# A change to a kernel

A Trainium2 kernel in Tile. Each change is traced through the code before it is run; then its result is given, and at the end why.

## The inputs

From the reference program:

~~~python
D_MODEL = 1024
BATCH = 1
SEQ = 512
DEPTH = 1
DEC_BATCH = 1
DEC_SEQ = 2048
PAST_LEN = 128
N_HEADS = 8
QK_NOPE = 64
QK_ROPE = 32
V_DIM = 64
Q_RANK = 256
KV_RANK = 128
ATTN_W = N_HEADS * V_DIM
Q_BLOCK = 128
ROPE_THETA = 10000.0
SSM_W = D_MODEL // 2
SSM_GROUP = 16
SSM_GROUPS = SSM_W // SSM_GROUP
SSM_STATE = 64
N_DIR = 2
DT_MIN = 1e-3
DT_MAX = 1e-1
IN_W = Q_RANK + KV_RANK + QK_ROPE + SSM_W
MIX_W = ATTN_W + SSM_W
D_FF = 4 * D_MODEL
EPS = 1e-6
kernel_name = "hymba_s5_mla_encoder"
_first_inputs = setup_inputs
_narrow_inputs = setup_inputs
~~~

The reference program's inputs, by name, type and shape:

~~~text
x_prompt: float32 [1, 512, 1024]
x_sample: float32 [1, 2048, 1024]
norm1_g: float32 [1, 1024]
w_in: float32 [1, 1024, 928]
q_norm_g: float32 [1, 256]
w_uq: float32 [1, 256, 768]
kv_norm_g: float32 [1, 128]
w_ukv: float32 [1, 128, 1024]
lam_re: float32 [1, 2, 32, 64]
lam_im: float32 [1, 2, 32, 64]
log_dt: float32 [1, 2, 32]
b_re: float32 [1, 2, 32, 64, 16]
b_im: float32 [1, 2, 32, 64, 16]
c_re: float32 [1, 2, 32, 16, 64]
c_im: float32 [1, 2, 32, 16, 64]
d_skip: float32 [1, 512]
w_glu: float32 [1, 512, 512]
b_glu: float32 [1, 512]
attn_out_g: float32 [1, 512]
ssm_out_g: float32 [1, 512]
w_out: float32 [1, 1024, 1024]
norm2_g: float32 [1, 1024]
w_mlp1: float32 [1, 1024, 4096]
w_mlp2: float32 [1, 4096, 1024]
final_g: float32 [1024]
~~~

## The kernel

This version passes the check below. Parts that the changes do not touch are left out, as marked.

~~~python
from contextlib import ExitStack
import numpy as np
import concourse.bass as bass
import concourse.tile as tile
from concourse import mybir
F32 = mybir.dt.float32
F32R = mybir.dt.float32r
AF = mybir.ActivationFunctionType
ALU = mybir.AluOpType
AX = mybir.AxisListType
PSUM = bass.MemoryType.PSUM
D = 1024
TP, TS = 512, 2048
T = TP + TS
NB = T // 512
# ... lines 16 to 18 left out
SCALE = 1.0 / float(np.sqrt(96.0))
NJ = 322
FF = 4096
NG = 2
# ... lines 23 to 25 left out
WAIT = 14
DVE_SUM = (2, 4)
POOL_X = ()
GLU_AT = 20
GLU_LAG = 0.0
QB = 1
# ... lines 32 to 38 stand in the diff
QR = 2
E_STT = False
N2, N3 = 10, 6
K_AT = 2
S0, S1 = 5, 30
S0F = 9
# ... lines 45 to 64 left out
NW, NW2 = 4, 4
LP = 100
N2A = 2
QKV = [("k", 0), ("q", 4), ("v", 0), ("q", 5), ("k", 1), ("v", 1), ("q", 0), ("k", 2), ("v", 2), ("q", 1),
       ("k", 3), ("v", 3), ("q", 2), ("q", 3)]
UH = 10
# ... lines 71 to 76 stand in the diff
SPY = 1
MANUAL = (ENG.PE, ENG.Activation, ENG.DVE, ENG.Pool, ENG.SP)
def order(n):
    return np.arange(n).reshape(n // 8, 8).T.reshape(-1)
def result(gen):
    while True:
# ... lines 83 to 86 left out
def paced(state):
    while state:
# ... lines 89 to 96 left out
class Later:
# ... lines 98 to 101 left out
    def add(self, n, f):
        while len(self.due) < n:
            self.due.append([])
        self.due[n - 1].append(f)
    def step(self):
        for f in self.due.pop(0) if self.due else ():
            f()
class Weights:
# ... lines 110 to 112 left out
        self.raw, self.tiles = {}, {}
        self.n = [0, 0, 0]
        self.clock = self.used = 0
    def load(self, upto):
        while self.n[0] < min(upto, len(self.srcs)):
# ... lines 118 to 121 left out
    def cast(self, upto):
        while self.n[1] < min(upto, len(self.srcs)):
# ... lines 124 to 127 left out
            self.build.hi(wh, self.raw[i])
            self.tiles[i] = (wh, wl)
            self.n[1] += 1
    def rest(self, upto):
        while self.n[2] < min(upto, len(self.srcs)):
# ... lines 133 to 135 left out
            self.build.lo(wl, self.raw.pop(i), wh, self.srcs[i][1])
            self.n[2] += 1
    def tick(self):
        c = self.clock
        if c % 1 == 0:
            self.rest(int(c) + self.LO)
# ... lines 142 to 145 left out
    def take(self):
        self.rest(self.used + 1)
        self.used += 1
        return self.tiles.pop(self.used - 1)
class Build:
# ... lines 151 to 153 left out
    def dma(self, out, in_):
        self.nc.sync.dma_start(out=out, in_=in_)
    def hi(self, out, in_, **kw):
        self.nc.scalar.activation(out, in_, AF.Copy, **kw)
    def lo(self, out, in_, hi, eng=None):
        (eng or self.nc.vector).tensor_tensor(out, in_, hi.bitcast(F32), ALU.subtract)
    def mm3(self, ps, wh, wl, xh, xl, start=True, stop=True):
        mm = self.nc.tensor.matmul
        mm(ps, wh, xh, start=start, stop=False)
        mm(ps, wh, xl, start=False, stop=False)
        mm(ps, wl, xh, start=False, stop=stop)
    def pool(self, es, side, name, bufs, psum=False):
        kw = {"space": PSUM} if psum else {}
        return es.enter_context(self.tc.tile_pool(name=name, bufs=bufs, side=side, **kw))
# ... lines 168 to 181 left out
    def columns(self, sq, dim, ps_pool, sp, ptag, keep=None, by=None):
# ... lines 183 to 187 left out
        c = sp.tile([128, n], F32, tag="stcol", name="stcol") if keep is None else keep
# ... lines 189 to 206 left out
    def rstd(self, sq, dim, ps_pool, sp, ptag, keep=None, by=None):
        c = yield from self.columns(sq, dim, ps_pool, sp, ptag, keep, by)
        for _ in range(RS):
            yield
        return self.spread(c, ps_pool, ptag)
    def load_w(self, pool, raw_pool, name, nk, cols, step, gains=None, between=None):
        wh = pool.tile([128, nk, cols], F32R, name=name + "h")
        wl = pool.tile([128, nk, cols], F32R, name=name + "l")
        for k in range(0, nk, step):
            raw = raw_pool.tile([128, step, cols], F32, tag="wraw", name="wraw")
            self.dma(raw, self.i[name][:, k:k + step])
            if between is not None:
                between(k)
            if gains is None:
                self.hi(wh[:, k:k + step], raw)
                self.lo(wl[:, k:k + step], raw, wh[:, k:k + step])
                continue
            for j in range(step):
                g = gains[:, k + j:k + j + 1]
                self.hi(wh[:, k + j], raw[:, j], scale=g)
                self.nc.vector.scalar_tensor_tensor(wl[:, k + j], raw[:, j], g, wh[:, k + j].bitcast(F32),
                                                    ALU.mult, ALU.subtract)
        return wh, wl
    def ssum(self, x, n, sp, tag):
        nc = self.nc
        w = x.shape[-1]
        sq = sp.tile([128, n, w], F32, tag=tag, name=tag)
# ... lines 234 to 236 left out
        while m > 1:
# ... lines 238 to 240 left out
    def project_u(self, es):
        nc = self.nc
        S = "right"
        wp = self.pool(es, S, "uw", 1)
        rp = self.pool(es, S, "ur", UR)
# ... lines 246 to 248 left out
        sp = self.pool(es, S, "us", 1)
        pm = self.pool(es, S, "up", 6, True)
        pst = self.pool(es, S, "uq", 1, True)
        xh, xl = [], []
        def split_x(k):
            h_ = xp.tile([128, 512], F32R, tag="xh", name="xh")
            l_ = xp.tile([128, 512], F32R, tag="xl", name="xl")
            self.hi(h_, x[:, k])
            self.lo(l_, x[:, k], h_)
# ... lines 258 to 263 left out
        wh, wl = self.load_w(wp, rp, "w_u", 8, 512, 1, self.g1, first_x)
        yield 0.0
        for b in range(NB):
# ... lines 267 to 273 left out
            acc = sp.tile([128, 512], F32, tag="acc", name="acc", bufs=2)
            add = nc.vector if b in DVE_SUM else nc.gpsimd
            for k in range(8):
                sq = acc if k == 0 else sp.tile([128, 512], F32, tag="sq", name="sq", bufs=4)
# ... lines 278 to 280 left out
            r = result(self.rstd(acc, D, pst, sp, "stat", self.rsc[:, b]))
            rs = sp.tile([128, 512], F32, tag="rs", name="rs", bufs=2)
            nc.scalar.activation(rs, r, AF.Copy)
            self.dma(self.rs1[b:b + 1], rs[0:1])
            for ms in ((0, 1), (2, 3)):
                todo = [(m, pm.tile([128, 512], F32, tag="mm", name="mm")) for m in ms]
                for k in range(8):
                    for m, ps in todo:
                        c = slice(128 * m, 128 * m + 128)
                        self.mm3(ps, wh[:, k, c], wl[:, k, c], xh[k], xl[k], k == 0, k == 7)
# ... lines 291 to 302 left out
    def project_qkv(self, es):
        nc = self.nc
        S = "right"
        wp = self.pool(es, S, "qw", 1)
        sp = self.pool(es, S, "qs", 1)
        op = self.pool(es, S, "qo", QO)
        pm = self.pool(es, S, "qp", 3, True)
        rp = self.pool(es, S, "qr", QR)
        with ExitStack() as es_c:
            cp = self.pool(es_c, S, "cw", 1)
# ... lines 313 to 321 stand in the diff
                    for k in range(0, 8, 2):
                        x = xr.tile([128, 2, 256], F32, tag="x", name="x")
                        self.dma(x, self.i["xT"][:, k:k + 2, 256 * n:256 * n + 256])
                        xs[n] += [x[:, 0], x[:, 1]]
            def latents(b):
# ... lines 327 to 332 stand in the diff
                    for k in range(8):
                        h_ = xp.tile([128, 256], F32R, tag="xh", name="xh")
                        l_ = xp.tile([128, 256], F32R, tag="xl", name="xl")
                        self.hi(h_, x[k])
                        later.add(1, lambda k=k, h_=h_, l_=l_: self.lo(l_, x[k], h_))
                        xh.append(h_)
                        xl.append(l_)
                        later.step()
                        yield 0.4
                    later.step()
                    load_x(n + 1)
                    for m in (2, 0, 1, 3):
                        mm = 64 if m == 3 else 128
                        ps = pm.tile([128, 512], F32, tag="mm", name="mm")[0:mm, 0:256]
                        w_ = slice(128 * m, 128 * m + mm)
                        for k in range(8):
                            self.mm3(ps, wh[:, k, w_], wl[:, k, w_], xh[k], xl[k], k == 0, k == 7)
                            if k % 2:
# ... lines 351 to 361 stand in the diff
                                self.hi(d, ps)
                            else:
                                nc.vector.tensor_tensor(d, ps, rs[0:mm, t0:t0 + 256], ALU.mult)
                        later.add(2, out)
                while later:
                    later.step()
                    yield 0.4
            load_x(0)
# ... lines 370 to 382 stand in the diff
        def step(cost):
            later.step()
            return cost
        tok = slice(b * 512, (b + 1) * 512)
        cq_t = sp.tile([128, 512], F32, tag="cos", name="cos")
        sn_t = sp.tile([128, 512], F32, tag="sin", name="sin")
        sk_t = sp.tile([64, 512], F32, tag="sik", name="sik")
        self.dma(cq_t, self.i["cosT"][:, tok])
        self.dma(sn_t, self.i["sinT"][:, tok])
        self.dma(sk_t[32:64], self.i["sinK"][:, tok])
        tmp = lambda n: sp.tile([128, 512], F32, tag=f"r{n}", name=f"r{n}")
        sq = [tmp(n) for n in range(3)]
        for k in (2, 0, 1):
# ... lines 396 to 402 stand in the diff
                try:
                    next(r)
                except StopIteration as e:
                    r = e.value
# ... lines 407 to 423 stand in the diff
            via = turn[0] % PT == 0
            t = {}
            def first():
                t["o"] = o = op.tile(shape, F32R, tag="qk", name="qk")
                t["hl"] = h_, l_ = parts(o)
                t["x"] = ps
                if via:
                    t["x"] = op.tile([128, 512], F32, tag="ev", name="ev")
                    S.activation(t["x"], ps, AF.Copy)
                self.hi(h_, view(t["x"]))
            def second():
                self.lo(t["hl"][1], view(t["x"]), t["hl"][0], GP if via else V)
            later.add(EV, first)
            later.add(EV + 1, second)
            later.add(EV + 3, lambda: store(t["o"].bitcast(F32)))
        def put_rows(ps, store):
            put(ps, [128, 2, 512], lambda o: (o[:, 0], o[:, 1]), lambda x: x, store)
        kr = c[3]
        t1, t2 = tmp(0)[0:32], tmp(1)[0:32]
        ko = op.tile([32, 2, 512], F32R, tag="ro", name="kro", bufs=1)
        V.tensor_tensor(t1, kr[0:32], cq_t[0:32], ALU.mult)
        V.tensor_tensor(t2, kr[32:64], sk_t[32:64], ALU.mult)
        V.tensor_tensor(t1, t1, t2, ALU.add)
        later.add(1, lambda: self.hi(ko[:, 0], t1))
        later.add(2, lambda: self.lo(ko[:, 1], t1, ko[:, 0]))
        later.add(4, lambda: self.dma(self.Kr[b], ko.bitcast(F32)))
        yield step(1.2)
        rp_ = []
# ... lines 452 to 468 stand in the diff
                    c_, s_ = tmp(2 * m - 8), tmp(2 * m - 7)
                    later.add(EV, lambda c_=c_, ps=ps: V.tensor_tensor(c_, ps, cq_t, ALU.mult))
                    later.add(EV, lambda s_=s_, ps=ps: V.tensor_tensor(s_, ps, sn_t, ALU.mult))
                    rp_.append((c_, s_))
                    if m == 5:
# ... lines 474 to 476 left out
                        def rope(r_, x):
                            o = op.tile([128, 2, 512], F32R, tag="ro", name="qr", bufs=1)
                            self.hi(o[:, 0], x)
                            later.add(2, lambda: self.lo(o[:, 1], x, o[:, 0], GP))
# ... lines 481 to 483 left out
            yield step(1.1)
            yield step(1.1)
        while later:
            yield step(0.8)
# ... lines 488 to 496 left out
    def ssm_prep(self, kp, tp):
        nc = self.nc
        V, S = nc.vector, nc.scalar
        def t32(name, pool=tp, n=32):
            return pool.tile([128, n], F32, name=name)
# ... lines 502 to 509 stand in the diff
        V.tensor_tensor(zi, lim, dt, ALU.mult)
        S.activation(er, zr, AF.Exp)
        q, r = t32("q"), t32("r")
        V.tensor_scalar(q, zi, float(1 / (2 * np.pi)), 12582912.0, ALU.mult, ALU.add)
        V.tensor_scalar(q, q, 12582912.0, None, ALU.subtract)
        c1 = 6.28125
        c2 = float(np.float32(np.round((2 * np.pi - c1) * 2 ** 21) / 2 ** 21))
        c3 = float(np.float32(2 * np.pi - c1 - c2))
# ... lines 518 to 521 left out
        sn, cs = t32("sn"), t32("cs")
        S.activation(sn, r, AF.Sin)
        S.activation(cs, r, AF.Sin, scale=0.5)
# ... lines 525 to 533 left out
        while w < 8:
            bc = lambda c: P[:, c, :, w:w + 1].to_broadcast([128, 32, w])
            sl = slice(1, w + 1)
            dl = slice(w + 1, 2 * w + 1)
# ... lines 538 to 540 left out
        e8 = tp.tile([128, 2, 32], F32, name="e8")
        ca, sa = cs, sn
        for s in range(3):
            t1 = t32("sqa")
            dst_c, dst_s = (e8[:, 0], e8[:, 1]) if s == 2 else (t32(f"c{s}"), t32(f"s{s}"))
# ... lines 546 to 561 left out
        bc = lambda c: e8[:, c].unsqueeze(2).to_broadcast([128, 32, 8])
# ... lines 563 to 565 left out
        den, am = t32("den"), t32("am")
# ... lines 567 to 585 left out
        for d in range(2):
            ds = slice(64 * d, 64 * d + 64)
            V.tensor_copy(self.Cz[ds, 0, :, d], C[ds, 0])
            V.tensor_scalar(self.Cz[ds, 1, :, d], C[ds, 1], -1.0, None, ALU.mult)
        self.Dc = kp.tile([128, 32], F32, name="Dc")
        self.dma(self.Dc, self.i["Dm"])
        self.mask = kp.tile([128, NJ], F32, name="mask")
        self.dma(self.mask, self.i["mask"])
        self.Es = kp.tile([128, 2, 32, ES], F32, name="Es")
# ... lines 595 to 602 stand in the diff
        while w < 512:
            if w < ES:
                bc = lambda c: st_[:, c].unsqueeze(2).to_broadcast([128, 32, w])
                self.cmul(E[:, 0, :, w:2 * w], E[:, 1, :, w:2 * w], E[:, 0, :, 0:w], E[:, 1, :, 0:w],
                          bc(0), bc(1), (te[:, 0, :, 0:w], te[:, 1, :, 0:w]), (V, nc.gpsimd))
            else:
                n = EW.index(w)
                V.tensor_copy(self.Ek[:, n, 0:2], st_)
                V.tensor_scalar(self.Ek[:, n, 2], st_[:, 1], -1.0, None, ALU.mult)
            t1, nx = t32("sqe"), tp.tile([128, 2, 32], F32, tag="nx", name="nx")
            V.tensor_tensor(t1, st_[:, 1], st_[:, 1], ALU.mult)
            V.tensor_tensor(nx[:, 0], st_[:, 0], st_[:, 0], ALU.mult)
            V.tensor_tensor(nx[:, 0], nx[:, 0], t1, ALU.subtract)
            V.scalar_tensor_tensor(nx[:, 1], st_[:, 0], 2.0, st_[:, 1], ALU.mult, ALU.mult)
            V.tensor_copy(st_, nx)
            w *= 2
            yield
    def ssm(self, es):
        tc, nc = self.tc, self.nc
        V, S, GP, PE = nc.vector, nc.scalar, nc.gpsimd, nc.tensor
        L = "left"
        bp = self.pool(es, L, "sb", 1)
        wp = self.pool(es, L, "sw", 2)
        gp = self.pool(es, L, "sg", 2)
        ps_y = self.pool(es, L, "spy", 1, True)
        Ub = [bp.tile([128, NJ], F32, name=f"U{n}") for n in range(2)]
# ... lines 629 to 631 left out
        def prep(gb):
            gs = slice(NG * gb, NG * gb + NG)
# ... lines 634 to 636 left out
            flat = lambda x: x.rearrange("p c g t h -> p c g (t h)")
# ... lines 638 to 657 left out
            def kernel_rows():
                Mf = flat(t["M"])
                t["kw"] = kw = ps_y.tile([128, NG, 2, 16], F32, tag="y", name="kw")
                for g in range(NG):
                    gg = NG * gb + g
                    z = kw[0:16, g, 1]
                    PE.matmul(kw[:, g], Mf[:, 0, g], self.Cz[:, 0, gg], start=True, stop=False)
                    for c in range(2):
                        PE.matmul(z, Mf[:, c, g, 112:128], self.Cz[:, c, gg, 0], start=False, stop=False)
                    PE.matmul(z, self.ident[:, 0:16], t["dd"][:, g], start=False, stop=False)
                    PE.matmul(kw[:, g], Mf[:, 1, g], self.Cz[:, 1, gg], start=False, stop=True)
# ... lines 669 to 672 left out
            def store():
# ... lines 674 to 677 left out
            def spread():
                t["T"] = wp.tile([128, NG, 128], F32, tag="T", name="T")
# ... lines 680 to 682 left out
            def turn():
                t["tr"] = ps_y.tile([128, 2, NG, 128], F32, tag="y", name="tr")
                for c in range(2):
                    for g in range(NG):
                        PE.transpose(t["tr"][:, c, g], flat(t["M"])[:, c, g], self.ident)
            def turned():
                t["Mt"] = wp.tile([128, 2, NG, 128], F32, tag="Mt", name="Mt")
                self.hi(t["Mt"], t["tr"])
            t["C"] = C = bp.tile([128, 2, NG, 16], F32, tag=f"C{gb % 2}", name="C")
            m = products("M", bp, self.pin, (self.bb[:, 0, gs], self.bb[:, 1, gs]), ALU.subtract, ALU.add)
            o = products("O", wp, self.pout, (C[:, 0], C[:, 1]), ALU.subtract, ALU.add)
            stages = [(-5 + n, f) for n, f in enumerate(m)] + [(1.5, skip)]
            stages += [(4, kernel_rows), (6, rows_out), (8, store), (12, spread), (14, turn), (16, turned)]
            stages += [(2.5 + 1.2 * n, f) for n, f in enumerate(o)]
            return t, sorted(stages, key=lambda s: s[0])
        def group(gg, t):
            g = gg % NG
            m_, g8 = gg // 8, gg % 8
            U = Ub[gg % 2]
            s = {}
            def load():
                src = self.uT[m_][16 * g8:16 * g8 + 16].rearrange("h t j -> t h j")
                self.dma(U[:, 0:64], src[:, :, 0:64])
                self.dma(U[:, 65:321], src[:, :, 64:320])
            def start():
                s["E"] = gp.tile([128, 3, NJ], F32, tag="E", name="E")
                S.activation(s["E"][:, 0:2, 0:ES], self.Es[:, :, gg], AF.Copy)
            def scaled(n):
                w = EW[n]
                k = min(w, NJ - w)
# ... lines 713 to 715 left out
                S.activation(te[:, 1, 0, 0:k], E[:, 1, 0:k], AF.Copy, scale=en)
                S.activation(te[:, 1, 1, 0:k], E[:, 0, 0:k], AF.Copy, scale=ei)
                S.activation(te[:, 0, :, 0:k], E[:, 0:2, 0:k], AF.Copy, scale=er)
            def doubled(n):
                w = EW[n]
                k = min(w, NJ - w)
                GP.tensor_tensor(s["E"][:, 0:2, w:w + k], s["te"][:, 0, :, 0:k], s["te"][:, 1, :, 0:k], ALU.add)
            def rest():
                S.activation(s["E"][:, 2], s["E"][:, 1], AF.Copy, scale=-1.0)
            def decay():
                s["dec"] = gp.tile([128, NJ], F32, tag="dec", name="dec")
                S.activation(s["dec"], self.mask, AF.Copy, scale=self.r8[:, gg:gg + 1])
# ... lines 728 to 734 stand in the diff
                Sv, E, r, x = s["S"][:, :, 0:NJ], s["E"], s["r"], s["x"]
# ... lines 736 to 763 stand in the diff
                    PE.matmul(yp, O[:, 1 - c, g], x[:, 1 - c], start=False, stop=c == 1)
            def gelu():
                s["ge"] = gp.tile([128, NJ], F32, tag="ge", name="ge")
                S.activation(s["ge"], s["y"], AF.Gelu_apprx_tanh)
            def store():
                self.dma(self.gT[m_][16 * g8:16 * g8 + 16].rearrange("h t j -> t h j"), s["ge"])
            flat = lambda x: x.rearrange("p c g t h -> p c g (t h)")
            stages = [(-8, load), (-10, start)]
# ... lines 772 to 779 stand in the diff
        for _, f in first:
            f()
        yield "u0"
        ps_s = self.pool(es, L, "sps", 1, True)
        events = []
        for gb in range(1, G // NG):
            mats[gb], stages = prep(gb)
            events += [(20 * gb - 10 + s, 1, gb, f) for s, f in stages]
# ... lines 788 to 790 left out
        for s, _, _, f in sorted(events, key=lambda e: e[0]):
            while now + SLOT <= s:
# ... lines 793 to 795 left out
    def load_glu(self, k):
        self.dma(self.w_raw, self.i["w_glu"][:, k])
        self.hi(self.w_glu[0][:, k], self.w_raw)
        self.lo(self.w_glu[1][:, k], self.w_raw, self.w_glu[0][:, k])
    def glu(self, es, wp):
        nc = self.nc
        V, S, GP = nc.vector, nc.scalar, nc.gpsimd
        L = "left"
        gp = self.pool(es, L, "gg", 2)
        op = self.pool(es, L, "go", 1)
        pm = self.pool(es, L, "gps", 2, True)
        pn = self.pool(es, L, "gpn", 1, True)
        wh, wl = self.w_glu
        bg = wp.tile([128, 4], F32, name="bg")
# ... lines 810 to 812 left out
        def load(b):
            g[b] = gp.tile([128, 4, 512], F32, tag="g", name="g")
# ... lines 815 to 820 left out
        def split(b, k):
            if k == 0:
                gh[b] = gp.tile([128, 4, 512], F32R, tag="gh", name="gh")
                gl[b] = gp.tile([128, 4, 512], F32R, tag="gl", name="gl")
            self.hi(gh[b][:, k], g[b][:, k])
            self.lo(gl[b][:, k], g[b][:, k], gh[b][:, k])
        def keep(b, m, t):
            o = op.tile([128, 2, 512], F32R, tag="o", name="o", bufs=2)
            g_ = self.gm[:, 4 + m:5 + m]
            self.hi(o[:, 0], t, scale=g_)
            V.scalar_tensor_tensor(o[:, 1], t, g_, o[:, 0].bitcast(F32), ALU.mult, ALU.subtract)
            self.dma(self.sT[b][:, :, m], o.bitcast(F32))
            if m == 0:
                acc[b] = op.tile([128, 512], F32, tag="acc", name="acc", bufs=2)
                S.activation(acc[b], t, AF.Square, scale=0.5)
                return
            sq = op.tile([128, 512], F32, tag="sq", name="sq", bufs=2)
# ... lines 838 to 843 left out
        for k in range(4):
            split(0, k)
        for b in range(NB):
            for m in range(4):
                c = slice(128 * m, 128 * m + 128)
                ps = pm.tile([128, 512], F32, tag="mm", name="mm")
                for k in range(4):
                    self.mm3(ps, wh[:, k, c], wl[:, k, c], gh[b][:, k], gl[b][:, k], k == 0, k == 3)
                t = op.tile([128, 512], F32, tag="th", name="th", bufs=3)
                S.activation(t, ps, AF.Tanh, scale=0.5, bias=bg[:, m:m + 1])
                V.scalar_tensor_tensor(t, t, 1.0, g[b][:, m], ALU.add, ALU.mult)
                if b + 1 < NB:
                    split(b + 1, m)
# ... lines 857 to 863 left out
            if b + 2 < NB:
                load(b + 2)
        if SB == NB:
            result(self.columns(acc[NB - 1], 512, pn, op, "n", self.rss[:, NB - 1]))
    def attention(self, es):
        tc, nc = self.tc, self.nc
        V, S, GP, PE = nc.vector, nc.scalar, nc.gpsimd, nc.tensor
# ... lines 871 to 887 left out
        def load_q(job, pool=qp):
            q = pool.tile([97, 2, 2, 512], F32R, tag="q", name="q")
            (h, b, _, n), (h2, b2, _, _) = job
            for part, rows in ((self.Qn, slice(0, 64)), (self.Qr, slice(64, 96))):
                src = part[b:b2 + 1, h] if n > 1 else part[b, h:h2 + 1:2]
# ... lines 893 to 906 left out
        def maxpass(job, q):
            mx = ep.tile([128, 8, 4], F32, tag="mx", name="mx", bufs=2)
            nc_ = job[0][3]
            for i in range(8):
                h, _, c0, _ = job[i // 4]
                for c in range(nc_):
# ... lines 913 to 918 left out
                    PE.matmul(ps, q[0:96, i // 4, 0, i % 4 * 128:i % 4 * 128 + 128],
# ... lines 920 to 922 left out
            if nc_ > 1:
                m1 = ep.tile([128, 8], F32, tag="m1", name="m1", bufs=2)
# ... lines 925 to 929 left out
            PE.transpose(ps[0:8, 0:128], m1, self.ident)
            nm = ep.tile([8, 128], F32R, tag="nm", name="nm", bufs=2)
            S.activation(nm, ps[0:8, 0:128], AF.Copy, scale=-1.0)
# ... lines 933 to 942 left out
        def tick(a=None, i=0):
            st["n"] += 1
            n = st["n"]
            if a is not None:
                k, q = Kt[a.e], a.q
                b, ks = a.c0 + i // 4, slice(i % 4 * 128, i % 4 * 128 + 128)
                ps = ps_s.tile([128, 512], F32, tag="s", name="s")
                PE.matmul(ps, k[0:96, b, 1, ks], q[0:96, 0], start=True, stop=False)
                PE.matmul(ps, k[0:96, b, 0, ks], q[0:96, 1], start=False, stop=False)
                PE.matmul(ps, k[0:97, b, 0, ks], q[0:97, 0], start=False, stop=True)
# ... lines 953 to 955 left out
                self.hi(ph, ps)
# ... lines 957 to 960 left out
            for _ in range(2):
                if not ready or ready[0][0] >= n:
                    break
                _, o, j, h_, l_ = ready[0]
# ... lines 965 to 973 left out
                PE.matmul(o.A, v[:, t, o.e:o.e + 2].rearrange("p a d -> p (a d)"), h_,
                          start=(j == 0), stop=(j == o.n - 1))
                PE.matmul(o.B, vb.rearrange("p a d -> p (a d)"), l_, start=(j == 0), stop=False)
# ... lines 977 to 979 left out
            while late:
                o, j, ps_, h_, l_ = late.pop(0)
                self.lo(l_, ps_, h_)
                if j == 0:
                    o.prev = h_
                elif j == 1:
                    o.acc = ep.tile([128, 512], F32, tag="acc", name="acc", bufs=2)
# ... lines 987 to 992 left out
        def finish(a):
            e = a.e
            PE.matmul(a.B, onesel[:, e], a.acc, start=False, stop=True)
            o_ = slice(64 * e, 64 * e + 64)
            x_ = slice(64 * (1 - e), 64 * (1 - e) + 64)
            al = ep.tile([128, 512], F32, tag="al", name="al")
            bt = ep.tile([128, 512], F32, tag="bt", name="bt")
            S.activation(al[o_], a.A[x_], AF.Copy)
            S.activation(bt, a.B, AF.Copy)
# ... lines 1002 to 1008 left out
        def flush():
            while late or ready or st["fin"] is not None:
                result(tick())
                yield 0.6
        def run(job, q, plan, ahead=None):
# ... lines 1014 to 1016 left out
            for s in range(n):
# ... lines 1018 to 1024 left out
                for x in (0.5, 1):
                    next(t, None)
                    for i, (mp, total, s0, s1) in enumerate(plan):
                        while done[i] < total and done[i] * (s1 - s0) < total * (s + x - s0):
# ... lines 1029 to 1043 left out
        for _ in maxpass(jobs[0], qs[0]):
# ... lines 1045 to 1091 left out
    def attention_half(self, b, h, l, pp):
        nc = self.nc
        V, S, GP = nc.vector, nc.scalar, nc.gpsimd
# ... lines 1095 to 1100 left out
        for _ in range(AW if b < 2 else 4):
# ... lines 1102 to 1106 left out
        for _ in range(AW2):
# ... lines 1108 to 1114 left out
        for _ in range(AW3):
            yield
        later = Later()
# ... lines 1118 to 1129 left out
    def split(self, k, x, h, l, acc, scale=1.0):
# ... lines 1131 to 1135 left out
        for _ in range(NWA if b < 2 else NW):
# ... lines 1137 to 1139 left out
        row = (self.mr if tag == "rr" else self.mt).tile([128, 512], F32, tag=tag, name="r")
# ... lines 1141 to 1148 left out
    def mlp_pre(self, b, hx, pp, wo, loaded=None, tail=()):
        V = self.nc.vector
# ... lines 1151 to 1157 left out
        for _ in tail:
# ... lines 1159 to 1162 left out
        wait = WAIT if b < 2 else WAIT2
# ... lines 1164 to 1208 left out
        for _ in range(NW2A if b < 2 else NW2):
# ... lines 1210 to 1214 left out
        later = Later()
# ... lines 1216 to 1224 left out
        while later:
            yield
            later.step()
        self.streams[b] = (h, l, x)
        self.spare = None
    def mlp(self, b, side, last_in=None):
        nc = self.nc
        V, S, GP = nc.vector, nc.scalar, nc.gpsimd
        hs, ls, xa = self.streams[b]
        later = []
        todo = None
        def step():
            nonlocal todo
            for f in later.pop(0) if later else ():
                f()
            self.ws.tick()
            if todo is None:
                todo = side()
            if todo is not None:
                next(todo, None)
        def hidden():
            ps = self.mp.tile([128, 512], F32, tag="p", name="ps")
            for k0 in (0, 4):
                wh, wl = self.ws.take()
                for k in range(4):
                    if k % 2 == 0:
                        step()
                    self.mm3(ps, wh[:, k], wl[:, k], hs[:, k0 + k], ls[:, k0 + k],
                             k0 == 0 and k == 0, k0 == 4 and k == 3)
                    yield 0.64
            t = self.mt.tile([128, 512], F32, tag="t", name="t", bufs=TB)
# ... lines 1256 to 1258 left out
            later.extend([[lambda: S.activation(t, t, AF.Square)], [lambda: self.hi(zh, t)],
                          [lambda: self.lo(zl, t, zh)]])
            return zh, zl
        def project(zs, final, last=None):
            for m0 in (0, 4):
                ws = [self.ws.take() for _ in range(2)]
                n = 4 if m0 == 0 and final is not None and b > 0 else 1
                for m1 in range(0, 4, n):
                    ps = [self.mp.tile([128, 512], F32, tag="p", name="ps") for _ in range(n)]
                    for j, ((wh, wl), (zh, zl)) in enumerate(zip(ws, zs)):
                        for m in range(m1, m1 + n):
                            if (j if n == 1 else m % 2) == 0:
                                step()
                            self.mm3(ps[m - m1], wh[:, m], wl[:, m], zh, zl, j == 0, j == 1)
# ... lines 1273 to 1279 left out
        for f in range(nf):
            z = yield from hidden()
            zs.append(z)
            if f % 2 == 0 and f:
                yield from project(zs[f - 2:f], None)
        while todo is not None and next(todo, todo) is not todo:
            yield 1.28
        acc = self.mt.tile([128, 512], F32, tag="acc", name="acc", bufs=1)
# ... lines 1288 to 1292 left out
        last = Later() if b == NB - 1 else None
        yield from project(zs[nf - 2:nf], acc, last)
        if last is not None:
            last.step()
        self.sq = acc
    def mlp_tail(self, b, pp):
        xa = self.streams[b][2]
        for _ in range((TAIL_WAIT if b else 2) if b + 1 < NB else 1):
            yield
        r = yield from self.rstd(self.sq, D, pp, self.mt, "p")
        yield
        for k in range(8):
            self.nc.vector.scalar_tensor_tensor(xa[:, k], xa[:, k], self.gf[:, k:k + 1], r, ALU.mult, ALU.mult)
            n = 1 if b == NB - 1 else 2
# ... lines 1307 to 1310 left out
        P, V = self.nc.gpsimd, self.nc.vector
# ... lines 1312 to 1321 left out
    def mlps(self):
        self.streams = {}
        with ExitStack() as es, ExitStack() as es_r:
            L = "left"
# ... lines 1326 to 1341 left out
            def sides(b):
                nonlocal hr, wo
                if hr is None:
# ... lines 1345 to 1347 left out
                    wp = self.pool(es_r, "right", "wo", 5)
                    rp = self.pool(es_r, "right", "wor", 5)
                    self.mp = self.pool(es_r, "right", "mpr", 6, True)
                    wo = Weights(self, wp, rp, self.w_list("out") * 3)
                def gen():
                    if b > 1:
                        yield from self.mlp_tail(b - 1, mp)
                        yield from (None for _ in range(40))
                    if b + 1 < NB:
                        yield from self.mlp_pre(b + 1, hr if b % 2 else hl, mp, wo)
                return gen()
            loaded = {0: self.pre_load(0, hl)}
            for b in range(NB):
                if b < 2:
# ... lines 1362 to 1364 left out
                    yield from costed(self.mlp_pre(b, hl, mp, self.ws, loaded[b], tail))
                elif b not in self.streams:
                    yield "attend"
                    yield from costed(sides(b - 1))
                def last_in(b=b):
                    loaded[b + 1] = self.pre_load(b + 1, hl)
                yield from self.mlp(b, lambda b=b: sides(b), last_in if b == 0 else None)
            yield from costed(self.mlp_tail(NB - 1, mp))
    def scratch(self):
# ... lines 1374 to 1376 left out
        self.gT = d([4, 128, 8, NJ], F32, name="gT")
        self.Ks = d([NB, H, 64, 2, 512], F32, name="Ks")
        self.Qn = d([NB, H, 64, 2, 512], F32, name="Qn")
        self.Qr = d([NB, H, 32, 2, 512], F32, name="Qr")
        self.Kr = d([NB, 32, 2, 512], F32, name="Kr")
        self.Vs = d([NB, 4, 128, 8, 128], F32, name="Vs")
        self.Wd = [d([NG, 16, 15, 16], F32, name=f"Wd{g}") for g in range(G // NG)]
        self.rs1 = d([NB, 512], F32, name="rs1")
        self.aT = [d([128, 4, 512], F32, name=f"aT{b}") for b in range(NB)]
        self.sT = [d([128, 2, 4, 512], F32, name=f"sT{b}") for b in range(NB)]
        self.sums = [d([8, 512], F32, name=f"sum{b}") for b in range(NB)]
    def left(self, upto):
        yield PREP_AT
        with ExitStack() as gl:
            with ExitStack() as keep:
                kp = self.pool(keep, "left", "sk", 1)
                with ExitStack() as es:
                    yield from self.ssm_prep(kp, self.pool(es, "left", "st", 1))
                with ExitStack() as es:
                    yield from self.ssm(es)
            wp = self.pool(gl, "left", "gw", 1)
            self.w_glu = [wp.tile([128, 4, 512], F32R, name="w_glu" + c) for c in "hl"]
            self.w_raw = wp.tile([128, 512], F32, name="w_raw")
            yield from self.glu(gl, wp)
        if upto < 4:
            return
        yield from self.mlps()
    def right(self, upto):
        self.rsc = self.rsc_pool.tile([128, NB, 4], F32, name="rsc")
        self.rss = self.rsc_pool.tile([128, SB, 4], F32, name="rss")
        with ExitStack() as es:
            yield from self.project_u(es)
# ... lines 1409 to 1414 left out
        with ExitStack() as es:
            yield from self.attention(es)
# ... lines 1417 to 1429 left out
def drive(state, flags):
    while state:
# ... lines 1432 to 1449 left out
def layouts(inputs):
    f = {k: np.asarray(v) for k, v in inputs.items()}
    A = np.ascontiguousarray
    xs = [f["x_prompt"][0][order(TP)], f["x_sample"][0][order(TS)]]
    x = np.concatenate(xs, 0)
# ... lines 1455 to 1459 left out
    d["w_c"] = A(np.concatenate([w[:, :, 0:384], kr, kr[:, :, 16:32], kr[:, :, 0:16]], 2))
    uq = f["w_uq"][0].reshape(2, 128, 8, 96).transpose(1, 0, 2, 3)
    d["w_uq"] = A(np.concatenate([uq[..., 0:64].reshape(128, 2, 512), uq[..., 64:80].reshape(128, 2, 128),
                                  uq[..., 80:96].reshape(128, 2, 128)], 2))
    kv = f["w_ukv"][0].reshape(1, 128, 8, 128).transpose(1, 0, 2, 3)
    d["w_ukv"] = A(np.concatenate([kv[..., 0:64].reshape(128, 1, 512), kv[..., 64:].reshape(128, 1, 512)], 2))
    col = lambda v: v.reshape(-1, 128).T
    d["gains"] = A(np.concatenate([col(f["norm1_g"][0]), col(f["norm2_g"][0]), col(f["final_g"]),
                                   col(f["attn_out_g"][0]), col(f["ssm_out_g"][0]), col(f["q_norm_g"][0]),
                                   col(f["kv_norm_g"][0]), np.zeros((128, 1), np.float32)], 1))
    pos = np.concatenate([order(TP), order(TS)]).astype(np.float32)
    inv = (np.float32(10000.0) ** (-np.arange(0, 32, 2, dtype=np.float32) / np.float32(32))).astype(np.float32)
    ang = inv[:, None] * pos[None, :]
    cos, sin = np.cos(ang).astype(np.float32), np.sin(ang).astype(np.float32)
    d["cosT"] = A(np.tile(cos, (8, 1)))
    d["sinT"] = A(np.tile(sin, (8, 1)))
    d["sinK"] = A(np.concatenate([-sin, sin], 0))
    d["ident"] = np.eye(128, dtype=np.float32)
# ... lines 1478 to 1492 stand in the diff
    d["w_out"] = A(f["w_out"][0].reshape(8, 128, 8, 128).transpose(2, 1, 0, 3))
    d["w1"] = A(f["w_mlp1"][0].reshape(8, 128, 32, 128).transpose(2, 1, 0, 3))
    d["w2"] = A(f["w_mlp2"][0].reshape(32, 128, 8, 128))
    return d
def finish(yT):
    y = np.asarray(yT).transpose(1, 0, 2).reshape(D, T).T
    outs = []
    for y_, n in ((y[:TP], TP), (y[TP:], TS)):
        o = np.empty((1, n, D), np.float32)
# ... lines 1502 to 1504 left out
def kernel(**inputs):
    import concourse.bacc as bacc
    from concourse.bass_utils import run_bass_kernel_spmd
# ... lines 1508 to 1516 left out
~~~

## The check

Each version is built for the chip and then run in the instruction-level simulator with its race detector on. The run must end, and the outputs must be finite and agree with the reference within bounds. A version can fail by a data race, a semaphore race, a deadlock, NaN or inf, wrong values, a read of memory that it has not written, or a refusal by the build. The simulator fills memory that was never written with NaN and refuses most reads of bytes that still belong to an earlier tile. Tile gives a tile its slot at its first write; tiles of one tag take their slots in the order in which the code first writes them, while other ready work may be reordered; a deadlock over slots is found when the kernel is built.

## Change 1, to the kernel above

~~~diff
--- before.py
+++ after.py
@@ -32,7 +32,6 @@
 SPARE = True
 PT = 2
 MX = 3
-HB = 10
 SSM_COST = 6.5
 V_AT = 6
 UR = 3
@@ -71,6 +70,7 @@
 QO = 2
 QP = 3
 CX = 4
+HB = 10
 CB = 1
 A1_COST = 5.2
 DEC_SB = True
@@ -313,9 +313,11 @@
             xr = self.pool(es_c, S, "cx", CX)
             xp = self.pool(es_c, S, "ch", HB)
             wh, wl = self.load_w(cp, rp, "w_c", 8, 448, 1, self.g1)
-            kvh, kvl = self.load_w(wp, rp, "w_ukv", 1, 1024, 1)
-            uqh, uql = self.load_w(wp, rp, "w_uq", 2, 768, 1)
-            c, xs, normed = {}, {}, [-1]
+            ukv = wp.tile([128, 1, 1024], F32, name="w_ukv")
+            self.dma(ukv, self.i["w_ukv"])
+            uq = wp.tile([128, 2, 768], F32, name="w_uq")
+            self.dma(uq, self.i["w_uq"])
+            c, xs = {}, {}
             def load_x(n):
                 if n < 2 * NB:
                     xs[n] = []
@@ -327,6 +329,7 @@
                 later = Later()
                 rs = cp.tile([128, 512], F32, tag="rs", name="rs")
                 self.dma(rs, self.rs1[b:b + 1].to_broadcast([128, 512]))
+                c[b] = [None] * 4
                 for n in (2 * b, 2 * b + 1):
                     t0 = 256 * (n % 2)
                     x, xh, xl = xs.pop(n), [], []
@@ -351,11 +354,7 @@
                                 later.step()
                                 yield 0.65
                         if n == 2 * b:
-                            while m < 3 and normed[0] < b - 1:
-                                yield 0.65
-                            if m == 2:
-                                c[b] = [None] * 4
-                            c[b][m] = sp.tile([128, 512], F32, tag=f"c{m}", name=f"c{m}", bufs=2 if m == 3 else 1)
+                            c[b][m] = sp.tile([128, 512], F32, tag=f"c{m}", name=f"c{m}", bufs=2)
                         def out(m=m, mm=mm, ps=ps, t0=t0):
                             d = c[b][m][0:mm, t0:t0 + 256]
                             if m < 3:
@@ -370,13 +369,14 @@
             yield 1.0
             yield from latents(0)
             for b in range(NB - 1):
-                part = self.qkv(b, c, normed, sp, op, pm, (kvh, kvl, uqh, uql))
+                part = self.qkv(b, c, sp, op, pm, (ukv, uq))
                 yield from paced([[0.0, 0, part, None], [0.0, 1, latents(b + 1), None]])
-        yield from self.qkv(NB - 1, c, normed, sp, op, pm, (kvh, kvl, uqh, uql))
-    def qkv(self, b, c, normed, sp, op, pm, weights):
+        yield from self.qkv(NB - 1, c, sp, op, pm, (ukv, uq))
+    def qkv(self, b, c, sp, op, pm, weights):
         nc = self.nc
         V, S, GP = nc.vector, nc.scalar, nc.gpsimd
-        kvh, kvl, uqh, uql = weights
+        mm = nc.tensor.matmul
+        ukv, uq = weights
         cols = lambda m: slice(m * 128, (m + 1) * 128)
         later = Later()
         c = c.pop(b)
@@ -396,7 +396,6 @@
             S.activation(sq[k], c[k], AF.Square)
             yield 0.5
         GP.tensor_tensor(sq[0], sq[0], sq[1], ALU.add)
-        split = {}
         for n, (ks, gains, dim) in enumerate((((2,), self.gkv, 128), ((0, 1), self.gq, 256))):
             r = self.rstd(sq[ks[0]], dim, pm, sp, "mm", None, self.rsc[:, b])
             while True:
@@ -407,17 +406,8 @@
                     break
                 yield 0.8
             for j, k in enumerate(ks):
-                ch = sp.tile([128, 512], F32R, tag=f"ch{k}", name=f"ch{k}")
-                cl = sp.tile([128, 512], F32R, tag=f"cl{k}", name=f"cl{k}")
                 V.scalar_tensor_tensor(c[k], c[k], gains[:, j:j + 1], r, ALU.mult, ALU.mult)
-                split[k] = ch, cl
-                later.add(1, lambda ch=ch, k=k: self.hi(ch, c[k]))
-                later.add(2, lambda cl=cl, ch=ch, k=k: self.lo(cl, c[k], ch))
                 yield step(0.8)
-        for _ in range(3):
-            yield step(0.6)
-        normed[0] = b
-        (ckh, ckl), cq = split[2], [split[0], split[1]]
         turn = [0]
         def put(ps, shape, parts, view, store):
             turn[0] += 1
@@ -452,17 +442,17 @@
         for kind, m in QKV:
             ps = pm.tile([128, 512], F32, tag="mm", name="mm")
             if kind == "k":
-                self.mm3(ps, kvh[:, 0, cols(m)], kvl[:, 0, cols(m)], ckh, ckl)
+                mm(ps, ukv[:, 0, cols(m)], c[2], start=True, stop=True)
                 put_rows(ps, lambda o, m=m: self.dma(self.Ks[b][2 * m:2 * m + 2], o))
             elif kind == "v":
                 tt = slice(m * 128, (m + 1) * 128)
-                self.mm3(ps, ckh[:, tt], ckl[:, tt], kvh[:, 0, 512:], kvl[:, 0, 512:])
+                mm(ps, c[2][:, tt], ukv[:, 0, 512:], start=True, stop=True)
                 put(ps, [128, 4, 4, 64], lambda o: (o[:, :, 1:3], o[:, :, 0:4:3]),
                     lambda x: x.rearrange("p (a e d) -> p a e d", a=4, e=2),
                     lambda o, m=m: self.dma(self.Vs[b][m], o.rearrange("p a (e s) d -> p (a e) (s d)", e=2)))
             else:
                 for k in range(2):
-                    self.mm3(ps, uqh[:, k, cols(m)], uql[:, k, cols(m)], *cq[k], k == 0, k == 1)
+                    mm(ps, uq[:, k, cols(m)], c[k], start=k == 0, stop=k == 1)
                 if m < 4:
                     put_rows(ps, lambda o, m=m: self.dma(self.Qn[b][2 * m:2 * m + 2], o))
                 else:
@@ -502,8 +492,6 @@
         par = tp.tile([128, 3, 32], F32, name="par")
         self.dma(par, self.i["par"])
         lre, lim, ldt = par[:, 0], par[:, 1], par[:, 2]
-        sgn = t32("sgn", n=1)
-        self.dma(sgn, self.i["sgn"])
         dt, zr, zi, er = t32("dt"), t32("zr"), t32("zi"), t32("er")
         S.activation(dt, ldt, AF.Exp)
         V.tensor_tensor(zr, lre, dt, ALU.mult)
@@ -595,8 +583,7 @@
         self.Ek = kp.tile([128, len(EW), 3, 32], F32, name="Ek")
         E, te = self.Es, tp.tile([128, 2, 32, 16], F32, name="te")
         st_ = tp.tile([128, 2, 32], F32, name="step")
-        V.tensor_copy(st_[:, 0], e8[:, 0])
-        V.tensor_scalar(st_[:, 1], e8[:, 1], sgn[:, 0:1], None, ALU.mult)
+        V.tensor_copy(st_, e8)
         V.memset(E[:, 0, :, 0], 1.0)
         V.memset(E[:, 1, :, 0], 0.0)
         w = 1
@@ -728,7 +715,8 @@
             def inner():
                 s["S"] = ps_s.tile([128, 2, 512], F32, tag="S", name="S")
                 for c in range(2):
-                    PE.matmul(s["S"][:, c, 0:NJ], t["Mt"][:, c, g], U, start=True, stop=True)
+                    PE.matmul(s["S"][0:64, c, 0:NJ], t["Mt"][:, c, g, 0:64], U, start=True, stop=True)
+                    PE.matmul(s["S"][64:128, c, 0:NJ], t["Mt"][:, c, g, 64:128], U[:, ::-1], start=True, stop=True)
             def rotate():
                 s["r"] = gp.tile([128, 2, NJ], F32, tag="r", name="r", bufs=1)
                 s["x"] = gp.tile([128, 2, NJ], F32, tag="x", name="x")
@@ -736,28 +724,26 @@
                 V.tensor_tensor(r, Sv, E[:, 0:1].to_broadcast([128, 2, NJ]), ALU.mult)
                 V.tensor_tensor(x, Sv, E[:, 2:0:-1], ALU.mult)
                 V.tensor_tensor(r, x[:, ::-1], r, ALU.add)
-            def scan(back):
+            def scan(c):
                 dec = s["dec"]
-                if not back:
+                if c == 0:
                     s["Y"] = gp.tile([128, 2 * NJ + 2], F32, tag="Y", name="Y", bufs=1)
-                    V.memset(s["Y"][:, 1:2 * NJ + 1:2 * NJ - 1], 0.0)
-                rf, Y = s["r"].rearrange("p c j -> p (c j)"), s["Y"]
-                for c in (1, 0) if back else (0, 1):
-                    f_, e_ = slice(c * NJ, c * NJ + NJ), c * NJ + NJ
-                    if back:
-                        b_ = slice(e_ - 1, c * NJ - 1 if c else None, -1)
-                        V.tensor_tensor_scan(Y[64:128, b_], dec[64:128, ::-1], rf[64:128, b_], 0.0, ALU.mult, ALU.add)
-                    else:
-                        V.tensor_tensor_scan(Y[0:64, 2 + c * NJ:2 + e_], dec[0:64], rf[0:64, f_], 0.0,
-                                             ALU.mult, ALU.add)
+                    V.memset(s["Y"][:, 1:2], 0.0)
+                V.tensor_tensor_scan(s["Y"][:, 2 + c * NJ:2 + c * NJ + NJ], dec, s["r"][:, c], 0.0,
+                                     ALU.mult, ALU.add)
             def unrotate():
                 Yv = s["Y"][:, 1:2 * NJ + 1].rearrange("p (c j) -> p c j", c=2)
                 E, x = s["E"], s["x"]
                 V.tensor_tensor(x, Yv, E[:, 0:1].to_broadcast([128, 2, NJ]), ALU.mult)
                 V.tensor_tensor(Yv, Yv, E[:, 1:3], ALU.mult)
                 V.tensor_tensor(x[:, ::-1], Yv, x[:, ::-1], ALU.add)
+            def ordered(d):
+                if d == 0:
+                    s["v"] = gp.tile([128, 2, NJ], F32, tag="v", name="v")
+                ds = slice(64 * d, 64 * d + 64)
+                S.activation(s["v"][ds], s["x"][ds, :, ::1 - 2 * d], AF.Copy)
             def outer():
-                O, x = flat(t["O"]), s["x"]
+                O, x = flat(t["O"]), s["v"]
                 s["y"] = yp = ps_y.tile([128, NJ], F32, tag="y", name="yp")
                 PE.matmul(yp, t["T"][:, g], U, start=True, stop=False)
                 for c in range(2):
@@ -772,8 +758,9 @@
             step = 9.0 / len(EW)
             for n in range(len(EW)):
                 stages += [(-9.5 + step * n, lambda n=n: scaled(n)), (-9.5 + step * (n + 0.6), lambda n=n: doubled(n))]
-            stages += [(-0.4, rest), (-3.2, decay), (0, inner), (2, rotate), (4.5, lambda: scan(False)),
-                       (5.5, lambda: scan(True)), (6.5, unrotate), (9, outer), (11, gelu), (13, store)]
+            stages += [(-0.4, rest), (-3.2, decay), (0, inner), (2, rotate), (4.5, lambda: scan(0)),
+                       (5.5, lambda: scan(1)), (6.5, unrotate),
+                       (8.3, lambda: ordered(0)), (8.4, lambda: ordered(1)), (9.2, outer), (11, gelu), (13, store)]
             return stages
         mats = {}
         mats[0], first = prep(0)
@@ -1478,15 +1465,13 @@
     dn = lambda v: v.transpose(0, 2, 1).reshape(128, 32)
     ldt = np.broadcast_to(f["log_dt"][0][:, None, :], (2, 64, 32)).reshape(128, 32)
     d["par"] = A(np.stack([dn(f["lam_re"][0]), dn(f["lam_im"][0]), ldt], 1))
-    d["sgn"] = np.repeat(np.array([[1.0], [-1.0]], np.float32), 64, 0)
     d["Bm"] = A(np.stack([f[k][0].transpose(0, 2, 1, 3).reshape(128, 32, 16) for k in ("b_re", "b_im")], 1))
     d["Cm"] = A(np.stack([f[k][0].transpose(0, 3, 1, 2).reshape(128, 32, 16) for k in ("c_re", "c_im")], 1))
     d["Dm"] = np.zeros((128, 32), np.float32)
     d["Dm"][0:16] = f["d_skip"][0].reshape(32, 16).T
     mask = np.ones((128, NJ), np.float32)
-    mask[:, [64, 321]] = 0.0
-    mask[0:64, [0, 65]] = 0.0
-    mask[64:128, [63, 320]] = 0.0
+    mask[0:64, [64, 321, 0, 65]] = 0.0
+    mask[64:128, [257, 0, 258, 1]] = 0.0
     d["mask"] = mask
     d["w_glu"] = A(f["w_glu"][0].reshape(4, 128, 512).transpose(1, 0, 2))
     d["b_glu"] = A(f["b_glu"][0].reshape(4, 128).T)
~~~

### Trace

1. The hunks, in order.
- `HB = 10` moves down the constants, same value; pool "ch".
- `project_qkv`: F32 tiles `ukv` [128,1,1024] and `uq` [128,2,768] in pool "qw", filled by DMA, replace the hi/lo pairs; `normed` goes.
- `latents`: `c[b] = [None] * 4` moves up; the `normed` wait goes; tags `c0`..`c3` get `bufs=2`.
- `qkv`: tags `ch*`, `cl*` go; single fp32 matmuls into tag "mm" read `c[k]`.
- `ssm_prep`: `sgn` goes; `st_` is a copy of `e8`.
- `inner`: two matmuls per `c` into partitions 0:64 and 64:128 of PSUM tile `S`, the second with moving operand `U[:, ::-1]`.
- `scan(c)`: one 128-partition scan per `c` into `Y`; the memset covers column 1 only.
- `ordered(d)`: new tag "v" [128,2,322] in pool "sg"; `outer` reads it.
- Stage times; host: `sgn` dropped, `mask` columns changed.

2. `HB`. It is read only inside `project_qkv`, at call time, and it is defined before then. Nothing changes.

3. Are `ukv`, `uq` written before the first read? Both DMAs cover the whole tile with matching shapes and dtype F32, so no cast is asked of the sync queue. The old `load_w` calls passed no gains, so no scale is lost. `ukv[:, 0, cols(m)]` [128,128] against `c[2]` [128,512]; `c[2][:, tt]` against `ukv[:, 0, 512:]`: 512 fp32 columns, one bank. Both operands are F32 in SBUF, like `Mf` and `Cz` in `kernel_rows`. `start=k == 0, stop=k == 1` frames the q group. Closed.

4. Can dropping the `normed` wait deadlock the `c` tags? The wait protected one slot per tag; there are now two.
- b=0: `latents(0)` writes `c[0]` (slot A); `latents(1)` writes `c[1]` (slot B) while `qkv(0)` reads A.
- b=2: `latents(3)` writes `c[3]` only after `paced` has finished `qkv(1)`, the last reader of `c[1]`.
- b=4: the last `qkv` runs alone.
At most two tiles of a tag are live, and each slot's readers precede its next writer in program order. `c.pop(b)` finds its entry, since `latents(b)` ended a trip earlier. `c[k]` is normalised in place by `scalar_tensor_tensor` before the matmul loop, and Tile orders that read after the write. The three removed `yield step(0.6)` drained only the removed split closures; the order of "mm" tiles inside each generator is as before. No cycle appears.

5. Space, per partition. Weights: hi/lo pairs 8 + 12 KiB, now 4 + 6 KiB, a gain of 10 KiB. `ch*`/`cl*` free 12 KiB; the second slots of `c0`..`c2` cost 6 KiB. Tag "v" costs 2·322·4 = 2576 bytes × 2 on the left side, about 5 KiB. The right side shrinks by 16 KiB only during `project_qkv`; the totals for the other phases cannot be formed from the printed pools. PSUM tiles keep their shapes.

6. `inner`, PSUM. `S[:, c]` is one 2 KiB bank. The first matmul writes quadrants 0–1, the second 2–3. The Trainium skill, "PSUM — Partial Sum Buffer", states that a first matmul clears bits only for the quadrants it writes and that different column tiles may share a bank; its warning concerns row tiles, and both matmuls here contract over all 128 rows. Each has `start=True, stop=True`, so nothing accumulates. Output start 64 is a legal column position. `rotate` reads `[:, :, 0:NJ]`, all written. Sound.

7. Is `U[:, ::-1]` a legal moving operand? The partition dim is untouched; the free dim starts at column 321 with step −1 and ends at 0, inside the tile. On a negative step of the moving operand the Trainium skill does not say; it gives a negative column step only for weights and notes that later dims are copied as written. Columns 64 and 321 are not loaded by `load`, but `outer` already read all of `U`; their initial write sits in lines left out. The point stays a residual risk of refusal.

8. `Y` coverage. The tile has 646 columns; `unrotate` reads 1..644. The memset writes column 1, `scan(0)` writes 2..323, `scan(1)` writes 324..645, all on 128 partitions. The old second memset column, 644, is now inside `scan(1)`. No unwritten byte is read. The scan's inputs `dec` and `r[:, c]` both start at partition 0.

9. Shift, backward half. Let j' = 321 − j. `Yv[c][j']` is the state at j'−1, the inclusive backward state of j+1, as the old code read it. `Yv[0][0]` = 0. `Yv[1][0]` is column 323, the c=0 state at j'=321. For the backward rows that is the full prompt state, not zero. It lands at j'=0, j=321 after `ordered(1)`, a pad column, where the old code held the memset zero. Matmul columns are independent, so only `yp[:, 321]` changes, and it is finite. The reader of `gT` is left out; `load` maps data to 0:64 and 65:321 only, and the old forward rows already left a full state in pad column 64, so pads cannot be consumed as tokens.

10. Mask. Old backward zeros j = 64, 321, 63, 320 map to j' = 257, 0, 258, 1, exactly the new list; forward zeros 64, 321, 0, 65 are unchanged. Trips: j'=0 takes r=0 from the pad; j'=1 (j=320) restarts; j'=257 resets to the pad's zero, so the prompt's last chunk, j'=258, reads `Yv` = 0; j'=321 reads state 320'. The segments match.

11. Rotation. With E[j] = e^{iθj}, `rotate` forms real `S0·Er + S1·Ei`, imaginary `S1·Er − S0·Ei`, given `E[:, 2] = −E[:, 1]`: S·conj(E). `unrotate` multiplies by E at the reading column. A source at j'_s read at j'_r carries e^{iθ(j'_r − j'_s)}. The old backward rows, with negated θ, carried e^{iθ(j_s − j_r)}; j_s − j_r = j'_r − j'_s. The phases agree, so removing `sgn` is consistent. `e8` and `st_` are both [128,2,32].

12. `ordered`. d=0: step `1 - 0` = 1, rows 0:64. d=1: step −1, rows 64:128, reversing only the last dim, back to j order. Together they write all of `v`. A ScalarE Copy in fp32, SBUF to SBUF, into a different tile than its source. Order within a group: `unrotate` 6.5, `ordered` 8.3 and 8.4, `outer` 9.2, `gelu` 11. Groups come two per 20 units, about 10 apart, so `v` lives under one unit with two slots, and `x` is released earlier than before. The move of `outer` from 9 to 9.2 could reorder the single "y" slot against `kernel_rows`, `turn` only if one fell in that gap: prep offsets −10+4 = −6, −10+14 = 4 modulo 20 do not; the group offset line is left out.

13. Weighing. No certain fault was found. The open risks rank: a refusal of the reversed moving operand in `inner`, space for tag "v", the "y" order. The riskiest new access whose data can be traced is the backward read of `Y` in `unrotate`, closed by `mask[64:128, [257, 0, 258, 1]] = 0.0` with the memset of column 1. The version is expected to pass.

Verdict before the run: it passes the check (chance of passing: 74 in 100).

### Result

The version passed the check. It also gave the right result on a Trainium2 chip.

## Why change 1 passed

A near version failed with a data race:

~~~text
PsumBankConflict: PSUM bank conflict (core 0): PE WRITE(yp_1846) and the earlier PE WRITE(yp_1846) both use PSUM bank 0, partitions 0-31, and nothing orders them: the earlier instruction is PE instruction #590 and engine PE is only synchronized with PE instructions through #551. PSUM collision: two Tensor Engine matmuls from different row tiles (stationary operands at SBUF partitions 0 and 64, tiling mode 64x128) write the same PSUM bank quadrant (partitions 0-127 and 0-127) without ordering. The PE array runs different row tiles of one tiling mode concurrently; on trn2 this is NRT error 1004 (PSUM_COLLISION) at 4 or more fp32 columns per matmul and silently wrong sums at 1-2 columns.
[cut]
~~~

From that version to this one (the hunks that bear on the fault; 10 others are left out):

~~~diff
--- before.py
+++ after.py
@@ -748,11 +738,15 @@
                 V.tensor_tensor(Yv, Yv, E[:, 1:3], ALU.mult)
                 V.tensor_tensor(x[:, ::-1], Yv, x[:, ::-1], ALU.add)
+            def ordered(d):
+                if d == 0:
+                    s["v"] = gp.tile([128, 2, NJ], F32, tag="v", name="v")
+                ds = slice(64 * d, 64 * d + 64)
+                S.activation(s["v"][ds], s["x"][ds, :, ::1 - 2 * d], AF.Copy)
             def outer():
-                O, x = flat(t["O"]), s["x"]
+                O, x = flat(t["O"]), s["v"]
                 s["y"] = yp = ps_y.tile([128, NJ], F32, tag="y", name="yp")
                 PE.matmul(yp, t["T"][:, g], U, start=True, stop=False)
                 for c in range(2):
-                    PE.matmul(yp, O[0:64, 1 - c, g], x[0:64, 1 - c], start=False, stop=False)
-                    PE.matmul(yp, O[64:128, 1 - c, g], x[64:128, 1 - c, ::-1], start=False, stop=c == 1)
+                    PE.matmul(yp, O[:, 1 - c, g], x[:, 1 - c], start=False, stop=c == 1)
             def gelu():
                 s["ge"] = gp.tile([128, NJ], F32, tag="ge", name="ge")
@@ -766,5 +760,6 @@
                 stages += [(-9.5 + step * n, lambda n=n: scaled(n)), (-9.5 + step * (n + 0.6), lambda n=n: doubled(n))]
             stages += [(-0.4, rest), (-3.2, decay), (0, inner), (2, rotate), (4.5, lambda: scan(0)),
-                       (5.5, lambda: scan(1)), (6.5, unrotate), (9, outer), (11, gelu), (13, store)]
+                       (5.5, lambda: scan(1)), (6.5, unrotate),
+                       (8.3, lambda: ordered(0)), (8.4, lambda: ordered(1)), (9.2, outer), (11, gelu), (13, store)]
             return stages
         mats = {}
~~~

The fragile place is the PSUM tile `yp` in `outer`. Once the backward rows run in reversed column order, the two halves of `x` need different column orders. The near version handled that on TensorE with `O[0:64, 1 - c, g]` and `O[64:128, 1 - c, g]`: two 64-row matmuls per `c`, each writing all of `yp`. The message names this: "stationary operands at SBUF partitions 0 and 64, tiling mode 64x128", both writes to `yp_1846`, bank 0. The message gives the deciding rule, that different row tiles of one tiling mode must not write one bank quadrant without ordering. The Trainium skill, "PSUM — Partial Sum Buffer", agrees and adds that different column tiles may access one bank at the same time, on disjoint partitions.

This version undoes the reversal on ScalarE first: `S.activation(s["v"][ds], s["x"][ds, :, ::1 - 2 * d], AF.Copy)` fills both halves of `v`. Then `PE.matmul(yp, O[:, 1 - c, g], x[:, 1 - c], start=False, stop=c == 1)` contracts over all 128 partitions, so `yp` sees no row tiling. The split that remains, in `inner`, is on output partitions `0:64` and `64:128` with the full `U` as operand: column tiles in disjoint quadrants, which the rule allows. The chip run also gave the right result.

The trace in hindsight. One count is off: step 5 leaves out the raw pool "qr". Its tag "wraw" no longer holds the [128,1,1024] tile of `w_ukv`, so its two slots fall from 4096 to 1792 bytes each, and the right side shrinks by about 20.5 KiB during `project_qkv`, not 16. The error is on the safe side. Step 6 stated the deciding rule, row tiles against column tiles, but applied it only to `inner`; step 12 traced `ordered` without noting that it keeps `outer` at 128 rows. Steps 9 to 11 closed the values; the mask map 64, 321, 63, 320 to 257, 0, 258, 1 recounts.

Left-out lines carried step 7 (pad columns of `U`), step 9 (the reader of `gT`) and step 12 (the group offset); step 5 formed no total. The build, the simulator pass and the chip run settle the three open doubts for this version: `U[:, ::-1]` as a moving operand, space for tag "v", and the "y" slot order.

To carry over. When a change gives two partition halves different column orders around a matmul, check whether the split falls on the operands' partitions (row tiles) or on the output's (column tiles). Two matmuls from different row tiles of one tiling mode into one PSUM bank quadrant collide unless ordered; two column-tile matmuls into disjoint quadrants do not.
